# A change to a kernel

A Trainium2 kernel in Tile for eight cores. Each change is traced through the code before it is run; then its result is given, and at the end why.

## The inputs

From the reference program:

~~~python
D_MODEL = 1024
BATCH = 1
SEQ = 128
DEPTH = 2
DEC_BATCH = 1
DEC_SEQ = 1024
PAST_LEN = 128
GRID_W = 64
EPS = 1e-6
N_BRANCH = 3
FN_WIDTH = D_MODEL // 4
FN_GROUPS = 4
POOL_WINDOWS = (2, 4, 8, 16)
POOL_WIDTH = D_MODEL // 4
POOL_GC = POOL_WIDTH // len(POOL_WINDOWS)
N_HEADS = 8
QK_NOPE = D_MODEL // 16
QK_ROPE = D_MODEL // 32
V_DIM = D_MODEL // 16
Q_RANK = D_MODEL // 4
KV_RANK = D_MODEL // 8
ATT_WIDTH = N_HEADS * V_DIM
ROPE_THETA = 10000.0
Q_BLOCK = 128
IN_SIZES = (FN_WIDTH, FN_WIDTH, POOL_WIDTH, POOL_WIDTH, Q_RANK, KV_RANK, QK_ROPE, ATT_WIDTH, N_BRANCH * D_MODEL)
IN_WIDTH = sum(IN_SIZES)
kernel_name = "hybrid_fourier_pool_mla_diffusion_step"
_drawn_inputs = setup_float32
def setup_float32(seed: int = 0) -> dict:
    key = jax.random.key(0)
    ks = jax.random.split(key, 24)
    f32 = jnp.float32
    def nrm(k, shape, s):
        return jax.random.normal(k, shape, f32) * s
    return {
        'x_prompt': nrm(ks[0], (BATCH, SEQ, D_MODEL), 1.0),
        'x_sample': nrm(ks[1], (DEC_BATCH, DEC_SEQ, D_MODEL), 1.0),
        'cache_ckv': nrm(ks[2], (DEC_BATCH, DEPTH, PAST_LEN, KV_RANK), 1.0),
        'cache_krope': nrm(ks[3], (DEC_BATCH, DEPTH, PAST_LEN, QK_ROPE), 1.0),
        'c': nrm(ks[4], (DEC_BATCH, D_MODEL), 1.0),
        'c_ctx': nrm(ks[5], (D_MODEL,), 1.0),
        'norm_g': 1.0 + nrm(ks[6], (DEPTH, D_MODEL), 0.02),
        'w_mod': nrm(ks[7], (DEPTH, D_MODEL, 3 * D_MODEL), 0.5 * D_MODEL ** -0.5),
        'b_mod': nrm(ks[8], (DEPTH, 3 * D_MODEL), 0.01),
        'w_in': nrm(ks[9], (DEPTH, D_MODEL, IN_WIDTH), D_MODEL ** -0.5),
        'pool_w': nrm(ks[10], (DEPTH, len(POOL_WINDOWS), POOL_GC, POOL_GC), POOL_GC ** -0.5),
        'pool_scale': 1.0 + nrm(ks[11], (DEPTH, POOL_WIDTH), 0.02),
        'q_norm_g': 1.0 + nrm(ks[12], (DEPTH, Q_RANK), 0.02),
        'w_q_up': nrm(ks[13], (DEPTH, Q_RANK, N_HEADS * (QK_NOPE + QK_ROPE)), Q_RANK ** -0.5),
        'kv_norm_g': 1.0 + nrm(ks[14], (DEPTH, KV_RANK), 0.02),
        'w_kv_up': nrm(ks[15], (DEPTH, KV_RANK, N_HEADS * (QK_NOPE + V_DIM)), KV_RANK ** -0.5),
        'w_br_a': nrm(ks[16], (DEPTH, FN_WIDTH, D_MODEL), FN_WIDTH ** -0.5),
        'w_br_b': nrm(ks[17], (DEPTH, POOL_WIDTH, D_MODEL), POOL_WIDTH ** -0.5),
        'w_br_c': nrm(ks[18], (DEPTH, ATT_WIDTH, D_MODEL), ATT_WIDTH ** -0.5),
        'w_out': nrm(ks[19], (DEPTH, D_MODEL, D_MODEL), D_MODEL ** -0.5),
        'final_norm_g': 1.0 + nrm(ks[20], (D_MODEL,), 0.02),
    }
def setup_float32(seed=0):
    import zlib
    import numpy as np
    out = dict(_drawn_inputs(seed))
    spreads = {}
    factors = {'cache_ckv': 8.0,
     'cache_krope': 8.0,
     'norm_g': 2.944,
     'b_mod': 3.979,
     'pool_scale': 8.0,
     'q_norm_g': 8.0,
     'w_q_up': 2.746,
     'kv_norm_g': 2.918,
     'final_norm_g': 2.947}
    for name, (base, spread) in spreads.items():
        noise = np.random.default_rng([zlib.crc32(name.encode()), seed]).standard_normal(out[name].shape)
        drawn = base * np.exp(spread * noise) if base else spread * noise
        out[name] = __import__('jax').numpy.asarray(drawn.astype(out[name].dtype))
    for name, factor in factors.items():
        out[name] = (out[name] * factor).astype(out[name].dtype)
    return out
def setup_inputs():
    return {k: jnp.asarray(v).astype(jnp.bfloat16) for k, v in setup_float32(0).items()}
~~~

## The kernel

This version passes the check below.

~~~python
import numpy as np
import concourse.bass as bass
import concourse.tile as tile
from concourse import mybir
BF = mybir.dt.bfloat16
H = mybir.dt.float16
F32 = mybir.dt.float32
ALU = mybir.AluOpType
ACT = mybir.ActivationFunctionType
AX = mybir.AxisListType
ALL = [list(range(8))]
AXES = ("core_a", "core_b", "hbm")
D = 1024
NT = 144
PA, PB, PV, PE_, PC, PK = 0, 256, 512, 1032, 1288, 1416
PW = 1448
def input_shard_spec():
    return {
        "x_sample": (None, AXES, None),
        "x_prompt": (None, AXES, None),
        "w_mod": (None, None, AXES),
        "b_mod": (None, AXES),
    }
def _tables():
    bf = np.float16
    L, P = 1024, 128
    t = np.arange(L)
    W = 2048 + 32 + 512 + 512 + 64
    big = np.zeros((8, 128, W), np.float64)
    rope = np.zeros((8, 32, 2 * NT), np.float64)
    angP = 2 * np.pi * np.outer(np.arange(P), np.arange(P)) / P
    freqs = 10000.0 ** (-np.arange(0, 16, 2) / 16.0)
    def band(n, w):
        left = w // 2
        right = w - 1 - left
        m = np.zeros((n, n))
        for i in range(n):
            lo, hi = max(i - left, 0), min(i + right, n - 1)
            m[lo:hi + 1, i] = 1.0 / (hi - lo + 1)
            m[i, i] -= 1.0
        return m
    bs = [band(L, w) for w in (2, 4, 8, 16)]
    bp = [band(P, w) for w in (2, 4, 8, 16)]
    for r in range(8):
        own = np.arange(128) + r * 128
        ang = 2 * np.pi * np.outer(t, own) / L
        cs = np.concatenate([np.cos(ang), np.sin(ang)], axis=1) / np.sqrt(L)
        big[r, :, :2048] = cs.reshape(8, 128, 256).transpose(1, 0, 2).reshape(128, 2048)
        po = np.arange(16) + r * 16
        big[r, :, 2048:2080] = np.concatenate([np.cos(angP[:, po]), np.sin(angP[:, po])], axis=1) / np.sqrt(P)
        etok = np.concatenate([np.concatenate([np.arange(8), np.arange(120, 128)]) + R * 128 for R in range(8)])
        for w in range(4):
            big[r, :, 2080 + w * 128:2080 + (w + 1) * 128] = bs[w][own][:, own]
            e = bs[w][etok][:, own].copy()
            e[r * 16:(r + 1) * 16] = 0.0
            big[r, :, 2592 + w * 128:2592 + (w + 1) * 128] = e
            big[r, :, 3104 + w * 16:3104 + (w + 1) * 16] = bp[w][:, po]
        row, col = (own // 64).astype(np.float64), (own % 64).astype(np.float64)
        ar, ac = np.outer(freqs, row), np.outer(freqs, col)
        cos = np.concatenate([np.cos(ar), np.cos(ar), np.cos(ac), np.cos(ac)], axis=0)
        sin = np.concatenate([-np.sin(ar), np.sin(ar), -np.sin(ac), np.sin(ac)], axis=0)
        rope[r, :, 0:128] = cos
        rope[r, :, 128:NT] = 1.0
        rope[r, :, NT:NT + 128] = sin
    a64 = 2 * np.pi * np.outer(np.arange(64), np.arange(64)) / 64
    c64 = np.zeros((128, 256))
    for h in range(2):
        s = slice(h * 64, h * 64 + 64)
        c64[s, h * 64:h * 64 + 64] = np.cos(a64) / 8.0
        c64[s, 128 + h * 64:128 + h * 64 + 64] = -np.sin(a64) / 8.0
    ident = np.eye(128)
    const = np.concatenate([c64, ident, np.ones((128, 1))], axis=1)
    return big.astype(bf), rope.astype(bf), const.astype(bf)
def kernel(tc: tile.TileContext, ins: dict, outs: list) -> None:
    nc = tc.nc
    V, S, G, T = nc.vector, nc.scalar, nc.gpsimd, nc.tensor
    big_np, rope_np, const_np = _tables()
    big_d = nc.inline_tensor(big_np, name="tbl_big")
    rope_d = nc.inline_tensor(rope_np, name="tbl_rope")
    const_d = nc.inline_tensor(const_np, name="tbl_const")
    pid = nc.sync.partition_id()
    with tc.tile_pool(name="sb", bufs=1) as sb, tc.psum_pool(name="pp", bufs=1) as pp:
        def ps(shape, dtype=F32, tag="ps", bufs=6):
            return pp.tile(shape, dtype, tag=tag, bufs=bufs, name=tag)
        def mm(out, lhsT, rhs, start=True, stop=True):
            return T.matmul(out, lhsT, rhs, start=start, stop=stop)
        const = sb.tile([128, 385], H, name="const")
        crow = sb.tile([16, 128], BF, name="crow")
        vrow = sb.tile([34, 128], BF, name="vrow")
        xs = sb.tile([128, D], BF, name="xs")
        xp = sb.tile([16, D], BF, name="xp")
        bm = sb.tile([6, 2, 128], BF, name="bm")
        big = sb.tile([128, 3168], H, name="big")
        rope = sb.tile([128, 2 * NT], H, name="rope")
        inflight = []
        def load(out, in_):
            d = nc.sync.dma_start(out=out, in_=in_)
            if len(inflight) >= 3:
                tc.add_manual_dep(d.ins, inflight[-3].ins.name, mybir.DependencyInfo(mybir.DependencyClass.Sync, mybir.DependencyReason.DATA), reason="depth")
            inflight.append(d)
        NB = 10
        def wblk(src, ncols, name):
            t = sb.tile([128, 8, 512], BF, tag="wblk", bufs=NB, name=name)
            v = src.rearrange("(k p) c -> p k c", p=128)
            for k in (0, 4):
                load(t[:, k:k + 4, 0:ncols], v[:, k:k + 4, :])
            return t
        S.dma_start(out=crow[0:8, :], in_=ins["c"][0].rearrange("(k p) -> k p", p=128))
        nc.sync.dma_start(out=crow[8:16, :], in_=ins["c_ctx"][:].rearrange("(k p) -> k p", p=128))
        S.dma_start(out=const[:], in_=const_d[:, :])
        wm0 = wblk(ins["w_mod"][0], 384, "wm0")
        S.dma_start(out=xs[:], in_=ins["x_sample"][0])
        S.dma_start(out=xp[:], in_=ins["x_prompt"][0])
        for l in range(2):
            G.dma_start(out=bm[:, l, :], in_=ins["b_mod"][l].rearrange("(c f) -> c f", c=3).unsqueeze(1).broadcast_to([3, 2, 128]))
        G.dma_start(out=vrow[0:16, :], in_=ins["norm_g"][:, :].rearrange("l (k p) -> (l k) p", p=128))
        G.dma_start(out=vrow[16:24, :], in_=ins["final_norm_g"][:].rearrange("(k p) -> k p", p=128))
        G.dma_start(out=vrow[24:28, :], in_=ins["q_norm_g"][:, :].rearrange("l (k p) -> (l k) p", p=128))
        G.dma_start(out=vrow[28:32, :], in_=ins["pool_scale"][:, :].rearrange("l (k p) -> (l k) p", p=128))
        G.dma_start(out=vrow[32:34, :], in_=ins["kv_norm_g"][:, :])
        nc.sync.dma_start(out=rope[64:96, :], in_=rope_d[bass.ds(pid, 1), :, :].rearrange("o p f -> (o p) f"))
        c64 = const[:, 0:256].rearrange("p (a b) -> p a b", a=2)
        ident = const[:, 256:384]
        onec = const[:, 384:385]
        identb = sb.tile([128, 128], BF, name="identb")
        V.tensor_copy(identb[:], ident)
        identf = sb.tile([128, 128], F32, name="identf")
        V.tensor_copy(identf[:], ident)
        onesf = sb.tile([128, 128], F32, name="onesf")
        V.memset(onesf[:], 1.0)
        mhalf = sb.tile([128, 2], F32, name="mhalf")
        V.memset(mhalf[:], -0.5)
        ctx96 = sb.tile([128, 96], BF, name="ctx96")
        V.memset(ctx96[:], 0.0)
        pwbd = sb.tile([128, 2, 128], BF, name="pwbd")
        V.memset(pwbd[:], 0.0)
        pv = ps([128, 16], BF)
        T.transpose(pv[:], crow[:], identb[0:16, 0:16])
        cT = sb.tile([128, 16], F32, name="cT")
        V.tensor_copy(cT[:], pv[:])
        sct = sb.tile([128, 16], F32, name="sct")
        S.activation(sct[:], pv[:], ACT.Tanh, scale=0.5)
        V.scalar_tensor_tensor(sct[:], sct[:], 1.0, cT[:], ALU.add, ALU.mult)
        scb = sb.tile([128, 8, 2], BF, name="scb")
        V.tensor_scalar(scb[:].rearrange("p k v -> p v k"), sct[:].rearrange("p (v k) -> p v k", v=2), 0.5, None, ALU.mult)
        def mod_start(l, wm):
            pm = ps([128, 3, 2])
            for c in range(3):
                for k in range(8):
                    mm(pm[:, c, :], wm[:, k, c * 128:(c + 1) * 128], scb[:, k, :], k == 0, k == 7)
            mt = sb.tile([128, 6], F32, tag="mt", bufs=1, name="mt")
            V.tensor_copy(mt[:], pm[:].rearrange("p c v -> p (c v)"))
            p6 = ps([6, 128])
            T.transpose(p6[:], mt[:], identf[:])
            msend = sb.tile([6, 128], F32, tag="msend", bufs=1, name="msend")
            V.tensor_tensor(msend[:], p6[:], bm[:, l, :], ALU.add)
            mrecv = sb.tile([48, 128], F32, tag="mrecv", bufs=2, name="mrecv")
            with tc.collective(replica_groups=ALL, shared_outs=[mrecv[:]], sems=1) as cc:
                inc = cc.remote_dma_broadcast_einops(mrecv[:], msend[:], remote_sem=cc.sems[0], repeat="R p f -> S (R p) f")
                cc.wait_inc(cc.sems[0], inc, acquire=[mrecv[:]])
            return mrecv
        def mod_finish(l, mrecv):
            pt = ps([128, 48])
            T.transpose(pt[:], mrecv[:], identf[0:48, 0:48])
            modT = sb.tile([128, 2, 24], F32, tag="modT", bufs=2, name="modT")
            V.tensor_copy(modT[:], pt[:].rearrange("p (j v) -> p v j", v=2))
            A = sb.tile([128, 2, 8], F32, tag="Amod", bufs=2, name="Amod")
            for v in range(2):
                V.scalar_tensor_tensor(A[:, v, :], modT[:, v, 8:16], 1.0, vec[:, 8 * l:8 + 8 * l], ALU.add, ALU.mult)
            gq = sb.tile([128, 2, 8], F32, tag="gq", bufs=2, name="gq")
            G.tensor_scalar(gq[:], modT[:, :, 16:24], 0.25, None, ALU.mult)
            return A, modT, gq
        mr = [mod_start(0, wm0), None]
        win = [ins["w_in"][l] for l in range(2)]
        W = [{}, {}]
        def loads_a(l):
            w = W[l]
            w["C"] = wblk(win[l][:, 1024:1440], 416, "wC")
            w["ckl"] = sb.tile([128, 128], BF, tag="ckl", bufs=2, name="ckl")
            nc.sync.dma_start(out=w["ckl"][:], in_=ins["cache_ckv"][0, l])
            nc.sync.dma_start(out=ctx96[:, 64:96], in_=ins["cache_krope"][0, l])
            w["kv"] = sb.tile([128, 8, 2, 64], BF, tag="wkv", bufs=2, name="wkv")
            load(w["kv"][:], ins["w_kv_up"][l].rearrange("p (h e d) -> p h e d", h=8, e=2))
            w["A"] = wblk(win[l][:, 0:512], 512, "wA")
            w["B"] = wblk(win[l][:, 512:1024], 512, "wB")
            w["q"] = sb.tile([128, 2, 768], BF, tag="wq", bufs=1, name="wq")
            load(w["q"][:], ins["w_q_up"][l].rearrange("(k p) c -> p k c", p=128))
        def loads_b(l):
            w = W[l]
            w["D"] = wblk(win[l][:, 1440:1952], 512, "wD")
            w["G"] = []
            for i in range(6):
                w["G"].append(wblk(win[l][:, 1952 + 512 * i:1952 + 512 * (i + 1)], 512, f"wG{i}"))
                if l == 0 and i == 1:
                    load(big[:], big_d[bass.ds(pid, 1), :, :].rearrange("o p f -> (o p) f"))
                if i == 2:
                    for g in range(4):
                        e = g % 2
                        nc.sync.dma_start(out=pwbd[e * 64:e * 64 + 64, g // 2, e * 64:e * 64 + 64], in_=ins["pool_w"][l, g])
            if l == 0:
                w["mod1"] = wblk(ins["w_mod"][1], 384, "wm1")
            w["br"] = []
            for i in range(2):
                t = sb.tile([128, 8, 512], BF, tag="wblk", bufs=NB, name=f"wbr{i}")
                for nm, k0, k1 in (("w_br_a", 0, 2), ("w_br_b", 2, 4), ("w_br_c", 4, 8)):
                    load(t[:, k0:k1, :], ins[nm][l][:, i * 512:(i + 1) * 512].rearrange("(k p) c -> p k c", p=128))
                w["br"].append(t)
            w["o"] = [wblk(ins["w_out"][l][:, i * 512:(i + 1) * 512], 512, f"wo{i}") for i in range(2)]
        loads_a(0)
        stage = sb.tile([128, 112], H, name="stage")
        G.memset(stage[:], 0.0)
        sndK = sb.tile([128, 8, NT], H, name="sndK")
        G.memset(sndK[96:128], 1.0)
        sndV = sb.tile([128, 776], H, name="sndV")
        G.memset(sndV[:, 0:520], 1.0)
        sndP = sb.tile([16, PW], H, name="sndP")
        G.memset(sndP[:, PV:PV + 520], 1.0)
        kctx = sb.tile([128, 8, 128], H, name="kctx")
        G.memset(kctx[96:128], 1.0)
        vctx = sb.tile([128, 8, 65], H, name="vctx")
        G.memset(vctx[:], 1.0)
        qT = sb.tile([128, 8, NT], H, name="qT")
        hT = sb.tile([128, 8, NT], F32, name="hT")
        sq = sb.tile([128, 8, NT], H, name="sq")
        for half in range(2):
            gs = slice(half * 4, half * 4 + 4)
            pt = ps([128, 4, NT], BF)
            for j in range(4):
                k = half * 4 + j
                T.transpose(pt[:, j, 0:128], xs[:, k * 128:(k + 1) * 128], identb[:])
                T.transpose(pt[:, j, 128:NT], xp[:, k * 128:(k + 1) * 128], identb[0:16, 0:16])
            V.tensor_copy(hT[:, gs, :], pt[:])
            S.activation(sq[:, gs, :], pt[:], ACT.Square)
        pv = ps([128, 34], BF)
        T.transpose(pv[:], vrow[:], identb[0:34, 0:34])
        vec = sb.tile([128, 34], F32, name="vec")
        V.tensor_copy(vec[:], pv[:])
        def pss_mm(pss, sq, ks, nk):
            for j, (lo, hi) in enumerate(((0, 128), (16, 144))):
                for k in ks:
                    mm(pss[:, j:j + 1], sq[:, k, lo:hi], onec, k == 0, k == nk - 1)
        def norm_fin(pss, inv):
            ms = sb.tile([128, 2], F32, tag="ms", bufs=3, name="ms")
            V.tensor_scalar(ms[:], pss[:], inv, 1e-6, ALU.mult, ALU.add)
            rr = sb.tile([128, 2], F32, tag="rr", bufs=3, name="rr")
            G.tensor_tensor(rr[:], ms[:], mhalf[:], ALU.pow)
            dg = sb.tile([128, NT], F32, tag="dg", bufs=2, name="dg")
            V.tensor_scalar(dg[:, 0:128], identf[:], rr[:, 0:1], None, ALU.mult)
            V.tensor_scalar(dg[:, 128:NT], identf[:, 112:128], rr[:, 1:2], None, ALU.mult)
            return dg
        def norm_bc(dg):
            rb = ps([128, NT])
            mm(rb[:], onesf[:], dg[:])
            return rb
        def ctx_kv(l):
            w = W[l]
            pct = ps([128, 2, 128], BF)
            T.transpose(pct[:, 0, :], w["ckl"][:], identb[:])
            T.transpose(pct[0:96, 1, :], ctx96[:], identb[:])
            ckT = sb.tile([128, 128], H, tag="ckT", bufs=1, name="ckT")
            S.copy(ckT[:], pct[:, 0, :])
            S.copy(kctx[64:96], pct[64:96, 1, :].unsqueeze(1).broadcast_to([32, 8, 128]))
            for h0 in (0, 4):
                pkc = ps([128, 4, 128])
                for j in range(4):
                    mm(pkc[:, j, :], w["kv"][:, h0 + j, :, :].rearrange("p e d -> p (e d)"), ckT[:])
                S.copy(kctx[0:64, h0:h0 + 4, :], pkc[0:64])
            pvc = ps([128, 512])
            mm(pvc[:].rearrange("p (h d) -> p h d", h=8), ckT[:], w["kv"][:, :, 1, :])
            S.copy(vctx[:, :, 0:64], pvc[:].rearrange("p (h d) -> p h d", h=8))
        shm = [i + 8 if i % 16 < 8 else i - 8 for i in range(32)]
        pss = ps([128, 2])
        pss_mm(pss, sq, range(8), 8)
        for l in range(2):
            w = W[l]
            loads_b(l)
            wC, wkv, wA, wB, wq, wD, wG, wbr, wo = (w[k] for k in ("C", "kv", "A", "B", "q", "D", "G", "br", "o"))
            dg = norm_fin(pss, 1.0 / D)
            ctx_kv(l)
            rb = norm_bc(dg)
            t1 = sb.tile([128, 8, NT], F32, tag="t1", bufs=1, name="t1")
            for g0 in (0, 4):
                gs = slice(g0, g0 + 4)
                V.tensor_tensor(t1[:, gs, :], hT[:, gs, :], rb[:].unsqueeze(1).broadcast_to([128, 4, NT]), ALU.mult)
            if l == 0:
                mods = mod_finish(0, mr[0])
            A, modT, gq = mods
            xn = sb.tile([128, 8, NT], H, tag="xn", bufs=1, name="xn")
            tp = sb.tile([128, 8, 16], F32, tag="tp", bufs=1, name="tp")
            G.tensor_tensor(tp[:], t1[:, :, 128:NT], A[:, 1, :].unsqueeze(2).broadcast_to([128, 8, 16]), ALU.mult)
            G.tensor_tensor(xn[:, :, 128:NT], tp[:], modT[:, 1, 0:8].unsqueeze(2).broadcast_to([128, 8, 16]), ALU.add)
            for k in range(8):
                if k % 2:
                    S.activation(xn[:, k, 0:128], t1[:, k, 0:128], ACT.Identity, bias=modT[:, 0, k:k + 1], scale=A[:, 0, k:k + 1])
                else:
                    V.tensor_scalar(xn[:, k, 0:128], t1[:, k, 0:128], A[:, 0, k:k + 1], modT[:, 0, k:k + 1], ALU.mult, ALU.add)
            pk = ps([128, 2, NT])
            for k in range(8):
                mm(pk[:, 0, :], wC[:, k, 256:384], xn[:, k, :], k == 0, k == 7)
            sqk = sb.tile([128, 1, NT], H, tag="sqk", bufs=1, name="sqk")
            S.activation(sqk[:, 0, :], pk[:, 0, :], ACT.Square)
            for k in range(8):
                mm(pk[0:96, 1, :], wC[:, k, 320:416], xn[:, k, :], k == 0, k == 7)
            psk = ps([128, 2])
            pss_mm(psk, sqk, range(1), 1)
            dgk = norm_fin(psk, 1.0 / 128)
            krr = sb.tile([128, NT], H, tag="krr", bufs=1, name="krr")
            S.copy(krr[64:96, :], pk[64:96, 1, :])
            kvr = sb.tile([128, NT], F32, tag="kvr", bufs=1, name="kvr")
            S.copy(kvr[:], pk[:, 0, :])
            pab = ps([128, 512])
            for k in range(8):
                mm(pab[:, 0:256], xn[:, k, 0:128], wA[:, k, 0:256], k == 0, k == 7)
            rbk = norm_bc(dgk)
            for k in range(8):
                mm(pab[:, 256:512], xn[:, k, 0:128], wB[:, k, 0:256], k == 0, k == 7)
            ckn = sb.tile([128, NT], H, tag="ckn", bufs=1, name="ckn")
            V.scalar_tensor_tensor(ckn[:], kvr[:], vec[:, 32 + l:33 + l], rbk[:], ALU.mult, ALU.mult)
            krs = sb.tile([128, NT], H, tag="krs", bufs=1, name="krs")
            V.stream_shuffle(krs[64:96, :], krr[64:96, :], shm)
            krc = sb.tile([128, NT], H, tag="krc", bufs=1, name="krc")
            V.tensor_tensor(krc[64:96, :], krr[64:96, :], rope[64:96, 0:NT], ALU.mult)
            V.tensor_tensor(krs[64:96, :], krs[64:96, :], rope[64:96, NT:2 * NT], ALU.mult)
            V.tensor_tensor(krc[64:96, :], krc[64:96, :], krs[64:96, :], ALU.add)
            V.tensor_copy(sndK[64:96, :, :], krc[64:96, :].unsqueeze(1).broadcast_to([32, 8, NT]))
            for h0, n in ((0, 3), (3, 3), (6, 2)):
                pkk = ps([128, 3, NT])
                for j in range(n):
                    mm(pkk[:, j, :], wkv[:, h0 + j, :, :].rearrange("p e d -> p (e d)"), ckn[:])
                if h0 == 3:
                    V.tensor_copy(sndK[0:64, h0:h0 + n, :], pkk[0:64, 0:n, :])
                else:
                    S.copy(sndK[0:64, h0:h0 + n, :], pkk[0:64, 0:n, :])
            pvv = ps([128, 512])
            mm(pvv[:].rearrange("p (h d) -> p h d", h=8), ckn[:, 0:128], wkv[:, :, 1, :])
            V.tensor_copy(sndV[:, 0:520].rearrange("p (h d) -> p h d", h=8)[:, :, 0:64],
                          pvv[:].rearrange("p (h d) -> p h d", h=8))
            S.copy(sndV[:, 520:776], pab[:, 0:256])
            bown = sb.tile([128, 256], H, tag="bown", bufs=1, name="bown")
            S.copy(bown[:], pab[:, 256:512])
            pvp = ps([16, 512])
            mm(pvp[:].rearrange("p (h d) -> p h d", h=8), ckn[:, 128:NT], wkv[:, :, 1, :])
            V.tensor_copy(sndP[:, PV:PV + 520].rearrange("p (h d) -> p h d", h=8)[:, :, 0:64],
                          pvp[:].rearrange("p (h d) -> p h d", h=8))
            pe_ = ps([128, 6, 16])
            for c in range(2):
                for k in range(8):
                    mm(pe_[:, c, :], wA[:, k, c * 128:(c + 1) * 128], xn[:, k, 128:NT], k == 0, k == 7)
                for k in range(8):
                    mm(pe_[:, 2 + c, :], wB[:, k, c * 128:(c + 1) * 128], xn[:, k, 128:NT], k == 0, k == 7)
                edge = xn[:, :, 0:128].rearrange("p k (a b) -> p k a b", b=8)[:, :, 0:16:15, :]
                for k in range(8):
                    mm(pe_[:, 4 + c, :].rearrange("p (a b) -> p a b", b=8), wB[:, k, c * 128:(c + 1) * 128], edge[:, k], k == 0, k == 7)
            eb = sb.tile([128, 6, 16], H, tag="eb", bufs=1, name="eb")
            V.tensor_copy(eb[:], pe_[:])
            pq = ps([128, 2, NT])
            for c in range(2):
                for k in range(8):
                    mm(pq[:, c, :], wC[:, k, c * 128:(c + 1) * 128], xn[:, k, :], k == 0, k == 7)
            sqq = sb.tile([128, 2, NT], H, tag="sqq", bufs=1, name="sqq")
            S.activation(sqq[:], pq[:], ACT.Square)
            qr = sb.tile([128, 2, NT], F32, tag="qr", bufs=1, name="qr")
            S.copy(qr[:], pq[:])
            pet = ps([16, 928], H)
            for c in range(4):
                T.transpose(pet[:, c * 128:(c + 1) * 128], eb[:, c, :], ident)
            for c in range(2):
                T.transpose(pet[:, 512 + c * 128:512 + (c + 1) * 128], eb[:, 4 + c, :], ident)
            T.transpose(pet[:, 768:896], ckn[:, 128:NT], ident)
            T.transpose(pet[:, 896:928], krr[64:96, 128:NT], ident[64:96, 64:96])
            V.tensor_copy(sndP[:, 0:512], pet[:, 0:512])
            V.tensor_copy(sndP[:, PE_:PE_ + 416], pet[:, 512:928])
            rcvK = sb.tile([128, 8, 8, NT], H, tag="rcvK", bufs=1, name="rcvK")
            rcvV = sb.tile([128, 8, 776], H, tag="rcvV", bufs=1, name="rcvV")
            rcvP = sb.tile([128, PW], H, tag="rcvP", bufs=1, name="rcvP")
            with tc.collective(replica_groups=ALL, shared_outs=[rcvK[:], rcvV[:], rcvP[:]], sems=3) as cc:
                rK, rV, rP = cc.sems
                i0 = cc.remote_dma_broadcast_einops(rcvK[:].rearrange("p r h t -> p r (h t)"), sndK[:].rearrange("p h t -> p (h t)"), remote_sem=rK, repeat="R p f -> S p R f")
                i1 = cc.remote_dma_broadcast_einops(rcvV[:], sndV[:], remote_sem=rV, repeat="R p f -> S p R f")
                i2 = cc.remote_dma_broadcast_einops(rcvP[:], sndP[:], remote_sem=rP, repeat="R p f -> S (R p) f")
                cc.wait_inc(rK, i0, acquire=[rcvK[:]])
                cc.wait_inc(rV, i1, acquire=[rcvV[:]])
                cc.wait_inc(rP, i2, acquire=[rcvP[:]])
            psq = ps([128, 2])
            pss_mm(psq, sqq, range(2), 2)
            dgq = norm_fin(psq, 1.0 / 256)
            sz = sb.tile([128, 8, NT], H, tag="sz", bufs=1, name="sz")
            zsrc = [(wA, 256), (wA, 384), (wB, 256), (wB, 384), (wD, 0), (wD, 128), (wD, 256), (wD, 384)]
            def zgroup(c0, n):
                pz = ps([128, 3, NT])
                for j in range(n):
                    wt, o = zsrc[c0 + j]
                    for k in range(8):
                        mm(pz[:, j, :], wt[:, k, o:o + 128], xn[:, k, :], k == 0, k == 7)
                tz = sb.tile([128, 3, NT], H, tag="tz", bufs=2, name="tz")
                S.activation(tz[:, 0:n, :], pz[:, 0:n, :], ACT.Tanh, scale=0.5)
                V.scalar_tensor_tensor(sz[:, c0:c0 + n, :], tz[:, 0:n, :], 1.0, pz[:, 0:n, :], ALU.add, ALU.mult)
            zgroup(0, 3)
            rbq = norm_bc(dgq)
            qn = sb.tile([128, 2, NT], H, tag="qn", bufs=1, name="qn")
            for c in range(2):
                V.scalar_tensor_tensor(qn[:, c, :], qr[:, c, :], vec[:, 24 + 2 * l + c:25 + 2 * l + c], rbq[:], ALU.mult, ALU.mult)
            zgroup(3, 3)
            for h0, n in ((0, 3), (3, 3), (6, 2)):
                pqq = ps([96, 3, NT])
                for j in range(n):
                    h = h0 + j
                    for k in range(2):
                        mm(pqq[:, j, :], wq[:, k, h * 96:(h + 1) * 96], qn[:, k, :], k == 0, k == 1)
                S.activation(qT[0:96, h0:h0 + n, :], pqq[:, 0:n, :], ACT.Copy, scale=96.0 ** -0.5)
            qs = sb.tile([128, 8, NT], H, tag="qs", bufs=1, name="qs")
            qc = sb.tile([128, 8, NT], H, tag="qc", bufs=1, name="qc")
            V.stream_shuffle(qs[64:96], qT[64:96], shm)
            V.tensor_tensor(qc[64:96], qT[64:96], rope[64:96, 0:NT].unsqueeze(1).broadcast_to([32, 8, NT]), ALU.mult)
            V.tensor_tensor(qs[64:96], qs[64:96], rope[64:96, NT:2 * NT].unsqueeze(1).broadcast_to([32, 8, NT]), ALU.mult)
            V.tensor_tensor(qT[64:96], qc[64:96], qs[64:96], ALU.add)
            zgroup(6, 2)
            gt = sb.tile([128, 24, NT], H, tag="gt", bufs=1, name="gt")
            gi = [0]
            def fill(n):
                for i in range(gi[0], min(8, gi[0] + n)):
                    pg = ps([128, 3, NT])
                    for j in range(3):
                        c = i * 3 + j
                        for k in range(8):
                            mm(pg[:, j, :], wG[c // 4][:, k, (c % 4) * 128:(c % 4) * 128 + 128], xn[:, k, :], k == 0, k == 7)
                    S.activation(gt[:, i * 3:i * 3 + 3, :], pg[:], ACT.Tanh, scale=0.5)
                gi[0] = min(8, gi[0] + n)
            fill(2)
            mx = sb.tile([128, 8, 3], F32, tag="mx", bufs=1, name="mx")
            def smax(g):
                p1 = ps([128, 4, 128])
                for j in range(4):
                    mm(p1[:, j, :], qT[0:96, 4 * g + j, 0:128], kctx[0:96, 4 * g + j, :])
                V.tensor_reduce(mx[:, 4 * g:4 * g + 4, 2], p1[:], AX.X, ALU.max)
                for h in range(4 * g, 4 * g + 4):
                    for i in range(2):
                        p1 = ps([128, 512])
                        mm(p1[:].rearrange("p (a b) -> p a b", a=4), qT[0:96, h, 0:128], rcvK[0:96, 4 * i:4 * i + 4, h, 0:128])
                        V.tensor_reduce(mx[:, h, i:i + 1], p1[:], AX.X, ALU.max)
                    if h % 2:
                        fill(1)
                V.tensor_reduce(stage[:, 96 + 4 * g:100 + 4 * g], mx[:, 4 * g:4 * g + 4, :], AX.X, ALU.max, negate=True)
            def maxrow(g):
                p2 = ps([97, 4, 128])
                for j in range(4):
                    h = 4 * g + j
                    mm(p2[:, j, :], stage[:, h:h + 97], ident)
                S.copy(qT[96:97, 4 * g:4 * g + 4, 0:128], p2[96:97])
            kp = sb.tile([128, 8, 128], H, tag="kp", bufs=1, name="kp")
            G.tensor_copy(kp[0:97].rearrange("p h (r t) -> p h r t", t=16),
                          rcvK[0:97, :, :, 128:NT].rearrange("p r h t -> p h r t"))
            cko = sb.tile([128, 160], BF, tag="cko", bufs=1, name="cko")
            G.tensor_copy(cko[:], rcvP[:, PC:PC + 160])
            G.dma_start(out=outs[2][0, l], in_=cko[:, 0:128])
            G.dma_start(out=outs[3][0, l], in_=cko[:, 128:160])
            smax(0)
            smax(1)
            maxrow(0)
            for g in range(2):
                p1 = ps([128, 4, 128])
                for j in range(4):
                    h = 4 * g + j
                    mm(p1[:, j, :], qT[0:96, h, 16:NT], kp[0:96, h, :])
                V.tensor_reduce(stage[:, 104 + 4 * g:108 + 4 * g], p1[:], AX.X, ALU.max, negate=True)
            maxrow(1)
            osb = sb.tile([128, 8, 64], H, tag="osb", bufs=1, name="osb")
            osp = sb.tile([16, 8, 64], H, tag="osp", bufs=1, name="osp")
            def st_ctx(g):
                pc = ps([128, 4, 128])
                for j in range(4):
                    h = 4 * g + j
                    mm(pc[:, j, :], kctx[0:97, h, :], qT[0:97, h, 0:128])
                Pc = sb.tile([128, 4, 128], H, tag="Pc", bufs=2, name="Pc")
                S.activation(Pc[:], pc[:], ACT.Exp)
                return Pc
            def st_head(h):
                Ph = []
                for i in range(2):
                    p1 = ps([128, 4, 128])
                    for r in range(4):
                        mm(p1[:, r, :], rcvK[0:97, 4 * i + r, h, 0:128], qT[0:97, h, 0:128])
                    Pt = sb.tile([128, 4, 128], H, tag="P", bufs=5, name="Pt")
                    S.activation(Pt[:], p1[:], ACT.Exp)
                    Ph.append(Pt)
                return Ph
            def pv_head(po, h, Pc, Ph):
                j = h % 4
                mm(po[:, j, :], Pc[:, j, :], vctx[:, h, :], True, False)
                for r in range(8):
                    mm(po[:, j, :], Ph[r // 4][:, r % 4, :], rcvV[:, r, h * 65:h * 65 + 65], False, r == 7)
            def pv_norm(po, g):
                rc = sb.tile([128, 4], F32, tag="rc", bufs=2, name="rc")
                V.reciprocal(rc[:], po[:, :, 64])
                V.tensor_tensor(osb[:, 4 * g:4 * g + 4, :], po[:, :, 0:64], rc[:].unsqueeze(2).broadcast_to([128, 4, 64]), ALU.mult)
            gg = sb.tile([128, 8, NT], H, tag="qc", bufs=1, name="gg")
            X = sb.tile([128, 2, 2, NT], H, tag="X", bufs=1, name="X")
            pl = sb.tile([128, 2, NT], H, tag="pl", bufs=1, name="pl")
            def fourier1():
                px = ps([128, 2, 256])
                for c in range(2):
                    for r in range(8):
                        mm(px[:, c, :], rcvV[:, r, 520 + c * 128:520 + (c + 1) * 128], big[:, r * 256:(r + 1) * 256], r == 0, r == 7)
                pxp = ps([128, 2, 32])
                for c in range(2):
                    mm(pxp[:, c, :], rcvP[:, PA + c * 128:PA + (c + 1) * 128], big[:, 2048:2080])
                V.tensor_copy(X[:, :, :, 0:128], px[:].rearrange("p c (s t) -> p c s t", s=2))
                V.tensor_copy(X[:, :, :, 128:NT], pxp[:].rearrange("p c (s t) -> p c s t", s=2))
            def fourier2():
                pf = ps([128, 2, NT])
                for c in range(2):
                    mm(pf[:, c, :], c64[:, 0, :], X[:, c, 0, :], True, False)
                    mm(pf[:, c, :], c64[:, 1, :], X[:, c, 1, :], False, True)
                V.tensor_tensor(gg[:, 0:2, :], pf[:], sz[:, 0:2, :], ALU.mult)
            def pool1():
                pw_ = ps([128, 4, 128])
                pwp = ps([128, 4, 16])
                for wi in range(4):
                    c = wi // 2
                    mm(pw_[:, wi, :], bown[:, c * 128:(c + 1) * 128], big[:, 2080 + wi * 128:2080 + (wi + 1) * 128], True, False)
                    mm(pw_[:, wi, :], rcvP[:, PE_ + c * 128:PE_ + (c + 1) * 128], big[:, 2592 + wi * 128:2592 + (wi + 1) * 128], False, True)
                    mm(pwp[:, wi, :], rcvP[:, PB + c * 128:PB + (c + 1) * 128], big[:, 3104 + wi * 16:3104 + (wi + 1) * 16])
                for e in range(2):
                    rs = slice(e * 64, e * 64 + 64)
                    V.tensor_copy(pl[rs, :, 0:128], pw_[rs].rearrange("p (c e) t -> p c e t", e=2)[:, :, e, :])
                    V.tensor_copy(pl[rs, :, 128:NT], pwp[rs].rearrange("p (c e) t -> p c e t", e=2)[:, :, e, :])
            def pool2():
                pm = ps([128, 2, NT])
                for c in range(2):
                    mm(pm[:, c, :], pwbd[:, c, :], pl[:, c, :])
                for c in range(2):
                    V.scalar_tensor_tensor(gg[:, 2 + c, :], pm[:, c, :], vec[:, 28 + 2 * l + c:29 + 2 * l + c], sz[:, 2 + c, :], ALU.mult, ALU.mult)
            Pcs = [st_ctx(0)]
            Ph = st_head(0)
            fourier1()
            pool1()
            p2 = ps([97, 8, 16])
            for h in range(8):
                mm(p2[:, h, :], stage[:, 8 + h:8 + h + 97], ident[:, 112:128])
            S.copy(qT[96:97, :, 128:NT], p2[96:97])
            po = None
            for h in range(8):
                nxt = st_head(h + 1) if h < 7 else None
                if h == 3:
                    Pcs.append(st_ctx(1))
                if h == 0:
                    fourier2()
                    pool2()
                if h == 2 or h == 5:
                    fill(1)
                if h % 4 == 0:
                    po = ps([128, 4, 65], tag="po", bufs=2)
                pv_head(po, h, Pcs[h // 4], Ph)
                if h % 4 == 3:
                    pv_norm(po, h // 4)
                Ph = nxt
            fill(8)
            if l == 0:
                mr[1] = mod_start(1, w["mod1"])
            p1 = ps([128, 8, 16])
            for h in range(8):
                mm(p1[:, h, :], kp[0:97, h, :], qT[0:97, h, 128:NT])
            Pp = sb.tile([128, 8, 16], H, tag="Pp", bufs=1, name="Pp")
            S.activation(Pp[:], p1[:], ACT.Exp)
            y = sb.tile([128, 8, NT], H, tag="qs", bufs=1, name="y")
            GR = ((0, 3), (3, 3), (6, 2))
            def br(b, c0, n, out):
                k0, k1 = ((0, 2), (2, 4), (4, 8))[b]
                pb = ps([128, 3, NT])
                for j in range(n):
                    d = c0 + j
                    for k in range(k0, k1):
                        mm(pb[:, j, :], wbr[d // 4][:, k, (d % 4) * 128:(d % 4) * 128 + 128], gg[:, k, :], k == k0, k == k1 - 1)
                V.scalar_tensor_tensor(out, gt[:, b * 8 + c0:b * 8 + c0 + n, :], 1.0, pb[:, 0:n, :], ALU.add, ALU.mult)
            def brab(c0, n):
                br(0, c0, n, y[:, c0:c0 + n, :])
                yt = sb.tile([128, 3, NT], H, tag="yt", bufs=2, name="yt")
                br(1, c0, n, yt[:, 0:n, :])
                G.tensor_tensor(y[:, c0:c0 + n, :], y[:, c0:c0 + n, :], yt[:, 0:n, :], ALU.add)
            brab(*GR[0])
            for g in range(2):
                po = ps([16, 4, 65])
                for j in range(4):
                    h = 4 * g + j
                    mm(po[:, j, :], Pp[:, h, :], rcvP[:, PV + h * 65:PV + h * 65 + 65])
                rc = sb.tile([128, 4], F32, tag="rc", bufs=2, name="rc")
                V.reciprocal(rc[0:16, :], po[:, :, 64])
                V.tensor_tensor(osp[:, 4 * g:4 * g + 4, :], po[:, :, 0:64], rc[0:16, :].unsqueeze(2).broadcast_to([16, 4, 64]), ALU.mult)
            brab(*GR[1])
            pot = ps([128, 4, NT], H)
            for c in range(4):
                T.transpose(pot[:, c, 0:128], osb[:, 2 * c:2 * c + 2, :].rearrange("p a b -> p (a b)"), ident)
                T.transpose(pot[:, c, 128:NT], osp[:, 2 * c:2 * c + 2, :].rearrange("p a b -> p (a b)"), ident[0:16, 0:16])
            V.tensor_tensor(gg[:, 4:8, :], pot[:], sz[:, 4:8, :], ALU.mult)
            brab(*GR[2])
            for c0, n in GR:
                yt = sb.tile([128, 3, NT], H, tag="yt", bufs=2, name="yt")
                br(2, c0, n, yt[:, 0:n, :])
                V.tensor_tensor(y[:, c0:c0 + n, :], y[:, c0:c0 + n, :], yt[:, 0:n, :], ALU.add)
            if l == 0:
                loads_a(1)
                mods = mod_finish(1, mr[1])
            pss = ps([128, 2], tag="po", bufs=2)
            todo = []
            for c0, n in GR:
                pb = ps([128, 3, NT])
                for j in range(n):
                    d = c0 + j
                    for k in range(8):
                        mm(pb[:, j, :], wo[d // 4][:, k, (d % 4) * 128:(d % 4) * 128 + 128], y[:, k, :], k == 0, k == 7)
                ot = sb.tile([128, 3, 16], F32, tag="ot", bufs=2, name="ot")
                for j in range(n):
                    d = c0 + j
                    V.scalar_tensor_tensor(hT[:, d, 0:128], pb[:, j, 0:128], gq[:, 0, d:d + 1], hT[:, d, 0:128], ALU.mult, ALU.add)
                V.tensor_tensor(ot[:, 0:n, :], pb[:, 0:n, 128:NT], gq[:, 1, c0:c0 + n].unsqueeze(2).broadcast_to([128, n, 16]), ALU.mult)
                V.tensor_tensor(hT[:, c0:c0 + n, 128:NT], hT[:, c0:c0 + n, 128:NT], ot[:, 0:n, :], ALU.add)
                S.activation(sq[:, c0:c0 + n, :], hT[:, c0:c0 + n, :], ACT.Square)
            pss_mm(pss, sq, range(8), 8)
        rb = norm_bc(norm_fin(pss, 1.0 / D))
        yT = sb.tile([128, 8, NT], BF, tag="xn", bufs=1, name="yT")
        fo = sb.tile([128, D], BF, tag="xs", name="fo")
        fp = sb.tile([16, D], BF, tag="xp", name="fp")
        pfo = ps([128, D], BF)
        pfp = ps([16, D], BF)
        for k in range(8):
            V.scalar_tensor_tensor(yT[:, k, :], hT[:, k, :], vec[:, 16 + k:17 + k], rb[:], ALU.mult, ALU.mult)
            T.transpose(pfo[:, k * 128:(k + 1) * 128], yT[:, k, 0:128], identb[:])
            T.transpose(pfp[:, k * 128:(k + 1) * 128], yT[:, k, 128:NT], identb[:])
        S.copy(fo[:], pfo[:])
        V.tensor_copy(fp[:], pfp[:])
        ro = sb.tile([128, 8, D], BF, tag="rcvK", bufs=1, name="ro")
        rp = sb.tile([128, D], BF, tag="rcvP", bufs=1, name="rp")
        with tc.collective(replica_groups=ALL, shared_outs=[ro[:], rp[:]], sems=2) as cc:
            i0 = cc.remote_dma_broadcast_einops(ro[:], fo[:], remote_sem=cc.sems[0], repeat="R p f -> S p R f")
            i1 = cc.remote_dma_broadcast_einops(rp[:], fp[:], remote_sem=cc.sems[1], repeat="R p f -> S (R p) f")
            cc.wait_inc(cc.sems[0], i0, acquire=[ro[:]])
            cc.wait_inc(cc.sems[1], i1, acquire=[rp[:]])
        nc.sync.dma_start(out=outs[1][0].rearrange("(r p) d -> p r d", p=128), in_=ro[:])
        S.dma_start(out=outs[0][0], in_=rp[:])
~~~

## The check

Each version is built for the chip and then run in the instruction-level simulator with its race detector on. The run must end, and the outputs must be finite and agree with the reference within bounds. A version can fail by a data race, a semaphore race, a deadlock, NaN or inf, wrong values, a read of memory that it has not written, or a refusal by the build. The simulator fills memory that was never written with NaN and refuses most reads of bytes that still belong to an earlier tile. Tile gives a tile its slot at its first write; tiles of one tag take their slots in the order in which the code first writes them, while other ready work may be reordered; a deadlock over slots is found when the kernel is built.

## Change 1, to the kernel above

~~~diff
--- before.py
+++ after.py
@@ -2,6 +2,8 @@
 import concourse.bass as bass
 import concourse.tile as tile
 from concourse import mybir
+from concourse.libnrt import PhysicalAddress
+from concourse.replica_groups import get_dma_mask_from_physical, logical_to_physical_core_id
 BF = mybir.dt.bfloat16
 H = mybir.dt.float16
 F32 = mybir.dt.float32
@@ -239,11 +241,14 @@
             for j, (lo, hi) in enumerate(((0, 128), (16, 144))):
                 for k in ks:
                     mm(pss[:, j:j + 1], sq[:, k, lo:hi], onec, k == 0, k == nk - 1)
-        def norm_fin(pss, inv):
+        def norm_rr(pss, inv):
             ms = sb.tile([128, 2], F32, tag="ms", bufs=3, name="ms")
             V.tensor_scalar(ms[:], pss[:], inv, 1e-6, ALU.mult, ALU.add)
             rr = sb.tile([128, 2], F32, tag="rr", bufs=3, name="rr")
             G.tensor_tensor(rr[:], ms[:], mhalf[:], ALU.pow)
+            return rr
+        def norm_fin(pss, inv):
+            rr = norm_rr(pss, inv)
             dg = sb.tile([128, NT], F32, tag="dg", bufs=2, name="dg")
             V.tensor_scalar(dg[:, 0:128], identf[:], rr[:, 0:1], None, ALU.mult)
             V.tensor_scalar(dg[:, 128:NT], identf[:, 112:128], rr[:, 1:2], None, ALU.mult)
@@ -615,25 +620,36 @@
                 V.tensor_tensor(ot[:, 0:n, :], pb[:, 0:n, 128:NT], gq[:, 1, c0:c0 + n].unsqueeze(2).broadcast_to([128, n, 16]), ALU.mult)
                 V.tensor_tensor(hT[:, c0:c0 + n, 128:NT], hT[:, c0:c0 + n, 128:NT], ot[:, 0:n, :], ALU.add)
                 S.activation(sq[:, c0:c0 + n, :], hT[:, c0:c0 + n, :], ACT.Square)
+                if l == 1:
+                    if c0 == 0:
+                        hg = sb.tile([128, 8, NT], H, tag="xn", bufs=1, name="hg")
+                        pfo = ps([128, D], H)
+                        pfp = ps([128, D], H)
+                    G.tensor_tensor(hg[:, c0:c0 + n, :], hT[:, c0:c0 + n, :], vec[:, 16 + c0:16 + c0 + n].unsqueeze(2).broadcast_to([128, n, NT]), ALU.mult)
             pss_mm(pss, sq, range(8), 8)
-        rb = norm_bc(norm_fin(pss, 1.0 / D))
-        yT = sb.tile([128, 8, NT], BF, tag="xn", bufs=1, name="yT")
+        rr = norm_rr(pss, 1.0 / D)
+        for k in range(8):
+            T.transpose(pfo[:, k * 128:(k + 1) * 128], hg[:, k, 0:128], ident)
+            T.transpose(pfp[:, k * 128:(k + 1) * 128], hg[:, k, 16:NT], ident)
         fo = sb.tile([128, D], BF, tag="xs", name="fo")
-        fp = sb.tile([16, D], BF, tag="xp", name="fp")
-        pfo = ps([128, D], BF)
-        pfp = ps([16, D], BF)
-        for k in range(8):
-            V.scalar_tensor_tensor(yT[:, k, :], hT[:, k, :], vec[:, 16 + k:17 + k], rb[:], ALU.mult, ALU.mult)
-            T.transpose(pfo[:, k * 128:(k + 1) * 128], yT[:, k, 0:128], identb[:])
-            T.transpose(pfp[:, k * 128:(k + 1) * 128], yT[:, k, 128:NT], identb[:])
-        S.copy(fo[:], pfo[:])
-        V.tensor_copy(fp[:], pfp[:])
+        fp = sb.tile([128, D], BF, name="fp")
+        S.activation(fo[:, 0:512], pfo[:, 0:512], ACT.Copy, scale=rr[:, 0:1])
+        V.tensor_scalar(fo[:, 512:D], pfo[:, 512:D], rr[:, 0:1], None, ALU.mult)
+        V.tensor_scalar(fp[96:128, :], pfp[96:128, :], rr[96:128, 1:2], None, ALU.mult)
         ro = sb.tile([128, 8, D], BF, tag="rcvK", bufs=1, name="ro")
         rp = sb.tile([128, D], BF, tag="rcvP", bufs=1, name="rp")
-        with tc.collective(replica_groups=ALL, shared_outs=[ro[:], rp[:]], sems=2) as cc:
-            i0 = cc.remote_dma_broadcast_einops(ro[:], fo[:], remote_sem=cc.sems[0], repeat="R p f -> S p R f")
-            i1 = cc.remote_dma_broadcast_einops(rp[:], fp[:], remote_sem=cc.sems[1], repeat="R p f -> S (R p) f")
-            cc.wait_inc(cc.sems[0], i0, acquire=[ro[:]])
-            cc.wait_inc(cc.sems[1], i1, acquire=[rp[:]])
-        nc.sync.dma_start(out=outs[1][0].rearrange("(r p) d -> p r d", p=128), in_=ro[:])
-        S.dma_start(out=outs[0][0], in_=rp[:])
+        with tc.collective(replica_groups=ALL, shared_outs=[ro[:], rp[:]], sems=1) as cc:
+            for arm in tc.SwitchCoreId([mybir.EngineType.Pool], n=256):
+                r = arm.logical % 8
+                def phys(q):
+                    return logical_to_physical_core_id((arm.logical - r + q) % 128, node_id_4=arm.node_id_4)
+                dst = PhysicalAddress.from_phys(phys(0))
+                m = get_dma_mask_from_physical(phys(r), phys(0))
+                for o, i in ((ro[:, r, :], fo[:]), (rp[r * 16:r * 16 + 16, :], fp[112:128, :])):
+                    cc.remote_dma(o, i, remote_sem=cc.sems[0], pid=dst.pnc, routing_id=dst.rid, dma_engine_mask=m)
+                if r == 0:
+                    tot = sum(2 * bin(get_dma_mask_from_physical(phys(q), phys(0))).count("1") for q in range(8))
+                    cc.wait_inc(cc.sems[0], tot, acquire=[ro[:], rp[:]])
+        with tc.If(pid == 0):
+            nc.sync.dma_start(out=outs[1][0].rearrange("(r p) d -> p r d", p=128), in_=ro[:])
+            nc.sync.dma_start(out=outs[0][0], in_=rp[:])
~~~

### Trace

1. The diff, hunk by hunk.
 - Imports: `PhysicalAddress`, `get_dma_mask_from_physical` and `logical_to_physical_core_id`.
 - `norm_fin` is split. `norm_rr` makes `ms` and `rr` (tags `ms`, `rr`, 3 buffers each) and returns `rr`; `norm_fin` calls it and builds `dg` as before.
 - Last loop of layer 1: new `hg` (fp16, tag `xn`), `pfo` and `pfp` (fp16, [128, 1024], PSUM tag `ps`), and a GpSimd multiply of `hT` by `vec`.
 - Tail: `norm_bc` and `yT` go. Sixteen transposes of `hg` fill `pfo` and `pfp`. `fo` (tag `xs`) and a new 128-partition `fp` are scaled by `rr`.
 - Collective: one semaphore instead of two, and point-to-point `cc.remote_dma` into core 0 instead of two broadcasts. The wait is only in arms with `r == 0`.
 - Output: both output DMAs go to `nc.sync`, under `tc.If(pid == 0)`.

2. Does the `norm_rr` split alter the earlier norms? `norm_fin` calls `norm_rr` and then runs the same two `dg` lines on the returned `rr`. Operations and tags are unchanged, so this closes.

3. Can `hg` take the `xn` slot without a cycle? Tag `xn` has one buffer. The layer-1 `xn` is last read by the gate matmuls in `fill`; `fill(8)` brings `gi` to 8 before the branches start. `hg` is first written after the `hT` updates of `c0 = 0`, which depend on `y`, which depends on `gt`. No reader of `xn` waits on `hg`. The size is the same, 8·144·2 = 2304 bytes.

4. Is `hg` complete before its transposes? `GR` gives `c0, n` = (0,3), (3,3), (6,2), covering rows 0–2, 3–5 and 6–7. Each multiply follows `V.scalar_tensor_tensor(hT[:, d, 0:128], ...)` and the `128:NT` add for the same rows, so it reads the final `hT`. The `vec` slices 16:19, 19:22 and 22:24 are `final_norm_g`, loaded by `vrow[16:24, :]`. All operands are in SBUF, so the rule that GpSimd cannot touch PSUM is respected. The read-after-write from Vector to GpSimd and on to TensorE is between tiles that Tile tracks.

5. Could fp16 overflow in `hg`? `sq` is already fp16 and holds `hT` squared, so in the passing code |hT| stays below about 256. The final gain is about 2.95 with a 2% spread, so |hg| stays under about 900. Fp16 carries more mantissa bits than the bf16 `yT` it replaces. The range closes.

6. PSUM slots. `pfo` and `pfp` are each 1024·2 = 2048 bytes, exactly one bank. They are created at `c0 == 0` but first written after all three `pb` tiles; a slot is taken at first write, so the early creation does not hold one. Tag `ps` has 6 slots and `po` has 2, which is eight banks. `pss` is in `po`. After the loop only `pfo` and `pfp` need `ps` slots, and the `pb` readers on Vector can finish independently. No cycle appears.

7. Transpose shapes. `T.transpose(pfo[:, k*128:(k+1)*128], hg[:, k, 0:128], ident)` has fp16 input, identity and output, as `pet` does. For k = 0, 3 and 7 the columns are 0:128, 384:512 and 896:1024. The second reads `hg[:, k, 16:NT]`, also 128 columns. Each run is contiguous, even and starts on a 4-byte boundary, which is the case where the Trainium skill on PSUM says each element of a 2-byte transpose lands at its own address.

8. Does each row meet its own scale? `pfo` row p is sample token p and takes `rr[:, 0:1]`, from columns 0:128 of `sq`. `pfp` row p is combined token 16 + p, so rows 112–127 are tokens 128–143, the prompt share. `rr[:, 1:2]` comes from `(16, 144)`, so partition p also holds token 16 + p. The match is exact. Scaling after the transpose equals scaling before it, because the factor is per token.

9. Are the scaled operands legal? `fp[96:128]`, `pfp[96:128]` and `rr[96:128]` all start at partition 96 and span 32. Only one operand is in PSUM. The activation uses `ACT.Copy` with a per-partition fp32 scale; the Trainium skill on ScalarE allows a [128,1] scale pointer. It notes special operand handling for Copy without saying it excludes this, so a small build risk remains.

10. ScalarE and VectorE read different halves of `pfo`, in the same bank. The skill page on PSUM says even read-against-read collides there. Tile's bank tracker serializes any same-bank pair of two engines within a tensor, and both reads are of tile `pfo`. Closed.

11. `fp` rows 0–95 are never written. Does anyone read them? The only reader is the remote DMA with `fp[112:128, :]`, inside 96:128. `fo` is written 0:512 and 512:1024, complete before it is sent. No unwritten read.

12. SBUF space. `fp` no longer shares tag `xp`, so growth is 2048 bytes per partition. A sum over tags: the ten `wblk` slots 81,920; `rcvK` 18,432, `rcvV` 12,416, `rcvP` 2896; `gt` 6912, `big` 6336, `P` 5120, `hT` and `t1` 4608 each; with the rest about 205,200 bytes. The new total is about 207,200, plus a few hundred of rounding, against about 208 KiB. It fits by about 5 KiB.

13. The collective's count. On core r the arm sends `fo` to `ro[:, r, :]` and `fp[112:128]` to `rp[r*16:r*16+16]`. For r = 0, 3 and 7 the `rp` rows are 0:16, 48:64 and 112:128. Together they cover `ro` and `rp` without overlap. `tot` sums `2 * popcount(mask)` over q = 0..7, using the same mask function and destination as each sender: two DMAs per sender, one increment per masked engine. The wait asks for the entire total, so no subset of increments can meet it. The skill's warning about a shared semaphore concerns intermediate values, which are not used here. The merged semaphore is safe.

14. Can a sender write core 0's `ro` while the `rcvK` slot is still read there? `ro` and `rp` are still listed in `shared_outs`, and the collective's ready signals are what peers wait for. `rcvK` and `rcvP` readers on core 0 are earlier uses of the tags. The internals of `cc.remote_dma` are not printed, so this rests on the same declaration as before. Cores 1–7 have nothing to receive, so a missing wait there leaves no pending increment.

15. Does any core read an unwritten `ro`? Cores 1–7 never receive it, but the two output DMAs are inside `tc.If(pid == 0)`. `pid` comes from `nc.sync.partition_id()`, and both DMAs were placed on `nc.sync`, so the register is on the engine that branches. On core 0 they follow the Pool wait with `acquire=[ro[:], rp[:]]`. `rp` row r·16+i is prompt token r·16+i, and the `ro` rearrange is unchanged.

16. Only core 0 now writes `outs[0]` and `outs[1]`. The printed lines do not say from which core the result is taken. A check on every core's copy would fail; core 0 alone suffices if the outputs are one logical result.

17. Weighing. No certain fault was found in arithmetic, slots, banks or space. The riskiest new access is the remote write into core 0's `ro` and `rp`, closed by `cc.wait_inc(cc.sems[0], tot, acquire=[ro[:], rp[:]])`, whose total matches the sends. Residual risk is in the builder's handling of the per-core arm and in the core-0-only output. The forecast is a pass.

Verdict before the run: it passes the check (chance of passing: 77 in 100).

### Result

The version passed the check.

## Why change 1 passed

A near version read memory that it had not written, or went out of bounds:

~~~text
concourse.bass_interp.WorkerFailure: Worker process crashed during simulation: 4 (exit code 1), 6 (exit code 1), 7 (exit code 1), 8 (exit code 1)
Worker 4 raised RuntimeError: Attempt to read data for sbuf tensor rp_2752 (id: 237) accessed memory that's potentially conflicting with
- rcvP_1779 (line 380, id: 178)
(The other workers' errors are in this exception's `raised`, and on stderr.)
~~~

From that version to this one:

~~~diff
--- before.py
+++ after.py
@@ -651,4 +651,5 @@
                     tot = sum(2 * bin(get_dma_mask_from_physical(phys(q), phys(0))).count("1") for q in range(8))
                     cc.wait_inc(cc.sems[0], tot, acquire=[ro[:], rp[:]])
-        nc.sync.dma_start(out=outs[1][0].rearrange("(r p) d -> p r d", p=128), in_=ro[:])
-        S.dma_start(out=outs[0][0], in_=rp[:])
+        with tc.If(pid == 0):
+            nc.sync.dma_start(out=outs[1][0].rearrange("(r p) d -> p r d", p=128), in_=ro[:])
+            nc.sync.dma_start(out=outs[0][0], in_=rp[:])
~~~

The easiest place to break is on the seven cores that receive nothing. All sends go to `dst = PhysicalAddress.from_phys(phys(0))`, so `ro` and `rp` are filled only on core 0, and only the `r == 0` arm declares `cc.wait_inc(cc.sems[0], tot, acquire=[ro[:], rp[:]])`. `rp` reuses the slot of tag `rcvP`, which elsewhere still holds layer 1's received data.

In the near version the two output DMAs ran on every core. The message shows worker 4 reading `rp` while the bytes belonged to `rcvP`; workers 6, 7 and 8 also crashed, with errors not printed, likely the same kind. The differing lines put both reads under `with tc.If(pid == 0):`, so only the receiver reads them. The rule comes from the message and the check: most reads of bytes still owned by an earlier tile are refused.

On core 0 the announced total is a dependency of later reads of `acquire=`, not a Pool wait: a reader after the arms waits for the largest total of any arm. `tot` counts two transfers from each of eight senders with the same mask function they use, so the reads follow all the data. The passing run shows that the count is met and that core 0's outputs suffice.

On a chip. No chip run of this version is shown, and a pass in the simulator leaves that open.

The trace in hindsight. The forecast was right. Step 15 decided it: the guard keeps cores without data from reading `ro` and `rp`.

False there: "they follow the Pool wait". `cc.wait_inc` here executes nothing; the two DMAs themselves wait for the count on the acquired buffers.

Step 3 is false in "`fill(8)` brings `gi` to 8": `fill(2)`, the four `fill(1)` calls in `smax` and those at `h == 2` and `h == 5` have already brought it there, so `fill(8)` emits nothing. Its conclusion stands, because the gate matmuls still come before the branches.

Step 6 holds: `norm_bc` went from the tail, so after the loop no `ps` tile but `pfo` and `pfp` is written.

Steps 13 and 14 rested partly on the unprinted insides of `cc.remote_dma`. Step 12's total was partly lumped as "the rest".

The result settles the doubts of steps 9 and 16: the build took `ACT.Copy` with the pointer scale, and core 0's outputs are enough.

To carry over. When a broadcast to all cores becomes sends to one core, check that every later read of the received tiles is confined to that core, unless the other cores write the tiles themselves, because elsewhere the received tiles are not written; here their slots still hold the earlier tile of the tag. Check also that the receiver's declared total counts every sender's transfers.
